# A change to a kernel

A Trainium2 kernel in raw Bass. Each change is traced through the code before it is run; then its result is given, and at the end why.

## The inputs

From the reference program:

~~~python
D_MODEL = 1024
BATCH = 1
SEQ = 512
DEPTH = 2
HEAD_DIM = 64
GROUP_HEADS = 4
GROUP_WIDTH = GROUP_HEADS * HEAD_DIM
N_MIXERS = 4
MIX_WIDTH = N_MIXERS * GROUP_WIDTH
DIFF_HALF = HEAD_DIM // 2
MLSTM_CHUNK = 64
MLSTM_CONV = 4
HGRN_KEY = 64
HGRN_CHUNK = 16
NSA_KV_DIM = HEAD_DIM
CMP_LEN = 32
CMP_STRIDE = 16
SEL_BLOCK = 64
SEL_TOPK = 16
WINDOW = 512
Q_BLOCK = 128
N_GROUPS = 4
EXPERTS_PER_GROUP = 8
TOPK_IN_GROUP = 2
D_EXPERT = 256
EPS = 1e-6
NEG_INF = -1e30
LB_FLOOR = 1e-30
F32 = jnp.float32
IN_WIDTHS = (
    GROUP_WIDTH, GROUP_WIDTH, GROUP_WIDTH,
    GROUP_WIDTH, GROUP_WIDTH, GROUP_WIDTH, GROUP_HEADS, GROUP_HEADS, GROUP_WIDTH,
    GROUP_HEADS * HGRN_KEY, GROUP_HEADS * HGRN_KEY, GROUP_WIDTH, GROUP_WIDTH,
    GROUP_WIDTH, 6 * NSA_KV_DIM, 3 * GROUP_HEADS,
)
IN_COLS = sum(IN_WIDTHS)
kernel_name = "hymba_style_diffattn_mlstm_hgrn2_nsa_hmoe"
~~~

The reference program's inputs, by name, type and shape:

~~~text
x: float32 [1, 512, 1024]
norm_mix: float32 [2, 1024]
norm_ffn: float32 [2, 1024]
w_in: float32 [2, 1024, 3476]
w_out: float32 [2, 1024, 1024]
diff_q_gain: float32 [2, 32]
diff_k_gain: float32 [2, 32]
diff_lambda: float32 [2, 4, 32]
diff_sub_gain: float32 [2, 4, 64]
mlstm_conv: float32 [2, 4, 512]
mlstm_gate_bias: float32 [2, 2, 4]
mlstm_out_gain: float32 [2, 4, 64]
hgrn_lower_bounds: float32 [2, 256]
hgrn_out_gain: float32 [2, 4, 64]
nsa_cmp_pos: float32 [2, 2, 32, 64]
nsa_cmp_w1: float32 [2, 2, 2048, 64]
nsa_cmp_w2: float32 [2, 2, 64, 64]
nsa_q_gain: float32 [2, 64]
nsa_k_gain: float32 [2, 3, 64]
nsa_out_gain: float32 [2, 4, 64]
moe_w_group: float32 [2, 1024, 4]
moe_b_group: float32 [2, 4]
moe_w_expert: float32 [2, 1024, 32]
moe_b_expert: float32 [2, 32]
moe_w_gate: float32 [2, 4, 8, 1024, 256]
moe_w_up: float32 [2, 4, 8, 1024, 256]
moe_w_down: float32 [2, 4, 8, 256, 1024]
~~~

## The kernel

This version passes the check below. Parts that the changes do not touch are left out, as marked.

~~~python
import math
from contextlib import ExitStack
import numpy as np
import concourse.bass as bass
from concourse import mybir
F32 = mybir.dt.float32
I32 = mybir.dt.int32
ALU = mybir.AluOpType
ACT = mybir.ActivationFunctionType
AX = mybir.AxisListType
LAYERS, SEQ, DIM = 2, 512, 1024
P = 128
NC = SEQ // P
# ... lines 14 to 18 left out
EPS = 1e-6
NEG = -1e30
CMP_LEN, CMP_STRIDE = 32, 16
NCMP = (SEQ - CMP_LEN) // CMP_STRIDE + 1
# ... lines 23 to 49 left out
C_NM, C_NF, C_CONV, C_POS, C_LB, C_GB, C_QK, C_OG, CW = 0, 8, 16, 32, 64, 68, 70, 75, 83
K_ID, K_LVL, K_CAUS, K_CMPB, K_CMPV, K_SEG, K_IOTA = (
    0, 128, 896, 1024, 1520, 1644, 2156)
K_SLOT, K_BLK, K_THR, K_UP, K_FOLD, K_TOK, K_BASE, K_HALF, K_OOB, K_MASK, K_WAIT, KW_ALL = (
# ... lines 54 to 63 left out
ITERS, COL, UNITS, OUT_OF = [], [], [], []
# ... lines 65 to 77 left out
UNIT_OF = {i: n for n, u in enumerate(UNITS) for i in u}
LAST = [k not in OUT_OF[n + 1:] for n, k in enumerate(OUT_OF)]
# ... lines 80 to 88 left out
TABW = BLOCKS + 4
OUTSIDE = 8192
SECOND = 1024
# ... lines 92 to 98 stand in the diff
    out = []
    for k in range(len(UNITS) + 6):
# ... lines 101 to 115 left out
def psum_plan():
# ... lines 117 to 126 left out
    for l in range(LAYERS):
# ... lines 128 to 132 left out
        for g, parts in enumerate(PROJ):
# ... lines 134 to 187 left out
class Steps:
    def __init__(self, eng, own):
        self.eng, self.own, self.n = eng, own, {}
    def count(self, ins, sem):
        ins.then_inc(sem, 1)
        self.n[id(sem)] = self.n.get(id(sem), 0) + 1
        return self.n[id(sem)]
    def then(self, ins, sem=None):
        sem = self.own if sem is None else sem
        self.eng.wait_ge(sem, self.count(ins, sem))
def build(nc, d, out):
    ctx = ExitStack()
    with ctx:
# ... lines 201 to 204 left out
        X = sb("X", [P, NC, DIM])
        K = sb("K", [P, KW_ALL])
        R = sb("R", [P, RW])
        C = sb("C", [P, CW])
# ... lines 209 to 218 left out
        tok = area(0, [NC, DIM])
# ... lines 220 to 222 left out
        bias = area(29776, [8, 512])
# ... lines 224 to 252 left out
        U = M[:, 2048:4096].rearrange("p (a v i) -> p a v i", a=2, v=HD)
# ... lines 254 to 261 left out
        wdn = [area(a, [2, DIM]) for a in (4096, 10240, 29776, 13392, 35920, 37968, 15440)]
        h2n = area(23632, [2, DIM])
        h2T = area(21584, [KD, 2 * P])
        gi = area(12288, [TABW]).bitcast(I32)
        si = area(12340, [TABW]).bitcast(I32)
# ... lines 267 to 286 left out
        yc = area(25680, [NC, 2 * DIM])
        ident = K[:, K_ID:K_ID + P]
        caus = K[:, K_CAUS:K_CAUS + P]
        index = sb("index", [P, 2, 2], I32)
# ... lines 291 to 293 left out
        def small(*shape):
            n = int(np.prod(shape))
            v = st[:, at_st[0]:at_st[0] + n]
            at_st[0] += n
            if len(shape) == 2:
                v = v.rearrange("p (a b) -> p a b", a=shape[0])
            if len(shape) == 3:
                v = v.rearrange("p (a b c) -> p a b c", a=shape[0], b=shape[1])
            return v
        Hd, posb, Kc, KcT, Vc = small(NCMP), small(2), small(2, HD), small(2, CW32), small(HEADS, HD)
        nmax, psumcol, fac = small(len(ITERS)), small(len(ITERS)), small(len(ITERS))
        ms, rs = small(152), small(152)
        mgain = small(5)
        lam4, lam = small(2), small(1)
        cmx, cfac = small(16), small(16)
        gcol = small(2, NC, HEADS)
        mden = small(NC)
# ... lines 311 to 316 stand in the diff
        rx = (rx0, rx1)
        group_logits = Hv.rearrange("p c (g e) -> p c g e", g=GROUPS)
        rank, blk, quot = (small(2 * NC) for _ in range(3))
        ebf = small(TABW)
        which = small(2 * NC)
        wait = small(TABW)[0:1, :].bitcast(I32)
        oblk8 = small(2 * NC, EXPERTS)
        tmp = oblk8[:, 0:HEADS, :].rearrange("p a b -> p (a b)")
# ... lines 325 to 331 stand in the diff
        full = [sem(f"bank_full{i}") for i in range(8)]
# ... lines 333 to 337 left out
        moe = [{n: sem(f"{n}_{l}") for n in """tr_full tr_copied gu_full silu_done act_ready turned_full actT_ready
            y_full y_copied gather0 gather1 scatter0 scatter1 gather_index scatter_index""".split()
                + [f"{n}{i}" for n in ("gu_in", "dn_in") for i in range(RING)]}
               for l in range(LAYERS)]
        h_rows = nc.dram_tensor("h_rows", (2 * SEQ, 512), F32, kind="Internal").ap()
        m_rows = nc.dram_tensor("m_rows", (HEADS, SEQ), F32, kind="Internal").ap()
        x_rows = nc.dram_tensor("x_rows", (SEQ, DIM), F32, kind="Internal").ap()
# ... lines 345 to 350 left out
        def filled(ins, key):
            ins.then_inc(full[at[key][0]], 1)
# ... lines 353 to 356 left out
        def release(ins, key):
            ins.then_inc(free[at[key][0]], 1)
# ... lines 359 to 361 left out
        def x_ready(eng, l, c=NC - 1):
            if l:
                eng.wait_ge(s["x_new"], NC * (l - 1) + c + 1)
            else:
                eng.wait_ge(x_in[c], 16)
        def out_done(eng, l, u):
            if LAST[u]:
                ready(eng, (l,) + OUT_OF[u])
            else:
                eng.wait_ge(s["o_done"], INNER[-1] * l + INNER[u])
        def y_columns(v, m):
            a = (104, 120, 80, 136)[m]
            return v[:, a:a + 16].rearrange("p (c h) -> p c h", c=NC)
        def pairs(eng, l):
            eng.wait_ge(s["count_ready"], l + 1)
            return eng.value_load(ebt[0:1, BLOCKS:BLOCKS + 1], min_val=1, max_val=(BLOCKS - PEEL) // 2)
# ... lines 378 to 408 left out
        def _(sp):
            for c in range(NC):
                sp.dma_start(X[:, c, :], d["x"][P * c:P * (c + 1), :]).then_inc(x_in[c], 16)
# ... lines 412 to 456 left out
            def park(l):
                for c in range(NC):
                    for j in range(2):
                        copied(sp, (l, "wo", c, j))
                    sp.dma_start(x_rows[P * c:P * (c + 1), :], X[:, c, :]).then_inc(s["x_out"], 16)
# ... lines 462 to 464 left out
            def load_second(l):
# ... lines 466 to 471 left out
                sp.wait_ge(s["route_ready"], l + 1)
                down(l, 5, 1, fixed(5), None)
            def load_experts(l):
# ... lines 475 to 481 left out
                with sp.Fori(0, more) as turn:
                    for u in range(2):
                        e = turn * 2 + (PEEL + u)
                        x = bass.ds(sp.value_load(ebt[0:1, bass.ds(e, 1)], min_val=0, max_val=EXPERTS - 1), 1)
                        emptied = sp.value_load(wait[0:1, bass.ds(e, 1)], min_val=PEEL - RING + 1, max_val=BLOCKS)
                        gate_up(l, e, u, x, emptied)
                        down(l, e, u, x, emptied)
                sp.wait_ge(m["y_full"], PEEL - 4)
                if l + 1 < LAYERS:
                    load_in(l + 1, 0)
                sp.wait_ge(m["gu_full"], PEEL)
                sp.dma_start(X[:, :, :], x_rows.rearrange("(c p) n -> p c n", p=P)).then_inc(s["x_back"], 16)
                sp.wait_ge(m["tr_copied"], more * 2 + (PEEL + 1))
                if l + 1 < LAYERS:
                    load_parameters(l + 1)
                for u in range(2):
                    sp.wait_ge(m[f"scatter{u}"], more * 16 + 8 * PEEL)
# ... lines 499 to 537 left out
            for c in range(NC):
                x_ready(sp, LAYERS, c)
                sp.dma_start(out[P * c:P * (c + 1), :], X[:, c, :]).then_inc(s["out_done"], 16)
            sp.wait_ge(s["out_done"], 16 * NC)
        @block.tensor
        def _(pe):
# ... lines 544 to 551 left out
            def input_turned(l, c):
                pe.wait_ge(s["h_ready"], NC * l + c + 1)
# ... lines 554 to 600 left out
            def compress_keys(l):
                t = take(pe, (l, "ck"))
                pe.wait_ge(s["ck_n"], l + 1)
# ... lines 604 to 613 left out
            def attend(l):
                prob = scratch(l)
                for kind, i in attention_order():
                    if kind == "cp":
                        pe.wait_ge(s["cs_p"], l + 1)
# ... lines 619 to 628 left out
                    elif kind == "T":
                        u = UNITS[i]
                        if len(u) == 2:
                            pe.wait_ge(s["mixed"], MIXED[-1] * l + MIXED[i])
                        else:
                            pe.wait_ge(s["exp_done"], len(ITERS) * l + u[0] + 1)
                        for j in range(ITERS[u[0]][1] + 1):
                            last = pe.transpose(t[:, j * P:(j + 1) * P], prob[:, u[0] % RUN, j * P:(j + 1) * P], ident)
                    elif kind == "O":
# ... lines 638 to 648 left out
                        else:
                            last.then_inc(s["o_done"], 1)
# ... lines 651 to 787 left out
            def experts(l):
# ... lines 789 to 799 left out
                def down(e, u, n):
                    static = isinstance(e, int)
# ... lines 802 to 813 left out
                def step(e, u, n):
                    static = isinstance(e, int)
# ... lines 816 to 844 left out
                pe.wait_ge(m["gather1"], more * 16 + (8 * PEEL + 16))
            pe.wait_ge(s["const_in"], 16)
            for l in range(LAYERS):
# ... lines 848 to 899 left out
                pe.wait_ge(s["qkn_ready"], l + 1)
# ... lines 901 to 946 left out
        def _(pool):
            last_h_row, last_y_row = pool.to_reg(2 * SEQ - 1), pool.to_reg(4 * SEQ - 1)
            for l in range(LAYERS):
# ... lines 950 to 956 left out
                def column(table, i, e, u, sig, n):
                    pool.tensor_copy(index[:, i, u:u + 1], table[:, bass.ds(e, 1)]).then_inc(m[sig], 1)
                    done = pool.to_reg(n)
                    pool.wait_ge(s["route_ready"], l + 1)
                    pool.wait_ge(m[sig], done)
                    return index[:, i, u:u + 1]
                def gather(e, u):
                    static = isinstance(e, int)
                    pool.wait_ge(s["route_ready"], l + 1)
                    if not static or e >= 2:
                        pool.wait_ge(m["tr_full"], e - 1)
                    at_row = gi[:, e:e + 1] if static else column(gi, 0, e, u, "gather_index", e - (PEEL + 1))
                    pool.indirect_dma_start(
                        out=hg[:, u, :], out_offset=None, in_=h_rows,
                        in_offset=bass.IndirectOffsetOnAxis(ap=at_row, axis=0),
                        bounds_check=last_h_row, oob_is_err=False).then_inc(m[f"gather{u}"], 16)
# ... lines 973 to 980 stand in the diff
                        bounds_check=last_y_row, oob_is_err=False).then_inc(m[f"scatter{u}"], 16)
# ... lines 982 to 988 left out
                for u in range(2):
                    scatter(more * 2 + (PEEL - 2 + u), u)
# ... lines 991 to 999 stand in the diff
            def input_copied(l, c):
                t = ready(act, (l, "ht", c, 0))
                for k in range(4):
                    ins = act.activation(hT[:, k, c * P:(c + 1) * P], t[:, k * P:(k + 1) * P], ACT.Copy,
                                         scale=C[:, C_NM + k:C_NM + k + 1])
                release(ins, (l, "ht", c, 0))
            def rows_norm(l, c):
                for j in range(2):
# ... lines 1008 to 1020 stand in the diff
                    .then_inc(s["h2_ready"], 1)
            def root(l, u, a):
                act.wait_ge(s["mean"], ROOTS * l + u + 1)
                act.activation(a, a, ACT.Sqrt).then_inc(s["root"], 1)
            def evens(l, name, col, tiles=range(0, KD, 2)):
                for k in tiles:
                    t = ready(act, (l, name, k))
                    release(act.activation(hT[:, k, :], t[:, :], ACT.Copy, scale=C[:, col + k:col + k + 1]),
                            (l, name, k))
            def qk_tiles(l, k):
                t = ready(act, (l, "qk", k))
                for where, gain in QK_COPIES[k]:
                    ins = act.activation(qk_tile(where), t[:, :], ACT.Copy, scale=gain_column(gain))
                release(ins, (l, "qk", k))
            def copies(l, g, first, end):
                for kind, a, n, what, c in TILES[g][first:end]:
                    key = ptile(l, g, kind, what, c)
                    t = ready(act, key)
                    if kind == "n":
                        ins = act.activation(Pn[:, c, what:what + n], t[:, 0:n], ACT.Copy)
                    elif what[0] == "m":
                        ins = act.activation(mraw[:, int(what[1]), 3:], t[:, :], ACT.Copy)
                    else:
                        ins = act.activation(hqf[:, int(what[1]), :], t[:, :], ACT.Copy)
                    release(ins, key)
            def gates(l, a, n):
                act.activation(Pn[:, :, a:a + n], Pn[:, :, a:a + n], ACT.Sigmoid).then_inc(s["gsig"], 1)
            def experts(l):
# ... lines 1049 to 1055 left out
                def step(e, u, _):
                    static = isinstance(e, int)
                    act.wait_ge(m["gu_full"], e + 1)
                    if not static or e >= 2:
                        act.wait_ge(m["act_ready"], e - 1)
                    act.activation(sil[:, u, :], psum[2 + u][0:SLOTS, 0:FF], ACT.Silu).then_inc(m["silu_done"], 1)
                    if e >= 1 if static else u:
                        outputs(e - 1, 1 - u)
                    if e == PEEL - 1 if static else u:
# ... lines 1065 to 1076 stand in the diff
                    if c:
                        input_copied(l, c - 1)
# ... lines 1079 to 1088 left out
                act.activation(kk[:, :, :], hqf[:, 2:4, :], ACT.Sigmoid, scale=-1.0).then_inc(s["hsig"], 1)
                for j in range(2):
                    t = ready(act, (l, "ch", j))
                    r = slice(HD * j, HD * (j + 1))
                    sc.then(act.activation(posb[r, j:j + 1], t[r, NCMP:NCMP + 1], ACT.Copy))
                    o, hidden = Hd[r, :], t[r, 0:NCMP]
                    if j:
                        o = Hv[r, :, 0:NCMP]
                        hidden = hidden.rearrange("p (o n) -> p o n", o=1).to_broadcast([HD, HEADS, NCMP])
                    release(act.activation(o, hidden, ACT.Gelu_apprx_tanh, bias=posb[r, j:j + 1]), (l, "ch", j))
# ... lines 1099 to 1105 left out
                act.activation(hq, hq, ACT.Silu).then_inc(s["hsig"], 1)
                def level(lev):
# ... lines 1108 to 1114 stand in the diff
                level(3)
                copies(l, G_CI, 2, 3)
# ... lines 1117 to 1131 left out
                for j in range(P // HB):
                    t = ready(act, (l, "hu", j))[:, :].rearrange("p (a c v) -> p a v c", a=2, c=NC)
                    if j < P // HB - 1:
                        ins = act.activation(U[:, :, :, j + 1::4], t, ACT.Copy)
                    else:
                        ins = act.activation(U[:, :, :, 4::4], t[:, :, :, 0:NC - 1], ACT.Copy)
                    release(ins, (l, "hu", j))
# ... lines 1139 to 1153 left out
                sc.then(act.activation(gMt[:, :], gMt[:, :], ACT.Exp))
                act.activation(gMt[:, :], gMt[:, :], ACT.Ln, bias=1.0).then_inc(s["gate_b"], 1)
                copies(l, G_AQ, 1, 4)
                copied(act, (l, "gc"))
                act.activation(gcol[:, 1], gcol[:, 1], ACT.Exp, scale=-1.0).then_inc(s["en_d"], 1)
                def head(h):
                    for c in range(NC):
# ... lines 1161 to 1163 left out
                        if i >= 2:
                            act.wait_ge(s["w_ready"], NC * HEADS * l + i - 1)
# ... lines 1166 to 1184 stand in the diff
                        n = (ITERS[i][1] + 1) * P
                        copied(act, (l, "S", i))
# ... lines 1187 to 1189 left out
                        act.activation(prob[:, i % RUN, 0:n], negS[:, i % RUN, 0:n], ACT.Exp, scale=-1.0,
                                       bias=nmax[:, a:a + 1], accum_out=psumcol[:, a:a + 1]).then_inc(s["exp_done"], 1)
                    if k == 4:
                        act.wait_ge(s["cs_x"], l + 1)
                        act.activation(Sc, Sc, ACT.Exp).then_inc(s["cs_e"], 1)
                    if k >= 3:
                        u = k - 3
                        n = (ITERS[UNITS[u][0]][1] + 1) * P
                        t = ready(act, (l, "T", u))
# ... lines 1199 to 1208 stand in the diff
                for i in range(2):
                    act.wait_ge(s["rt_x"], 2 * l + i + 1)
                    a = rx[i]
# ... lines 1212 to 1214 left out
        def _(dve):
            sv = Steps(dve, s["dve_own"])
            then = sv.then
# ... lines 1218 to 1229 stand in the diff
                release(mul(hT[:, 4:8, c * P:(c + 1) * P], t[:, :].rearrange("p (k n) -> p k n", k=4),
                            C[:, C_NM + 4:C_NM + 8].rearrange("p (k o) -> p k o", o=1).to_broadcast([P, 4, P])),
                        (l, "ht", c, 1))
            def rows_norm(l, c):
                t = ready(dve, (l, "h2", c, 1))
                if c >= 2:
                    dve.wait_ge(s["routed"], 2 * l + c - 1)
# ... lines 1237 to 1245 stand in the diff
                    t = ready(dve, (l, name, k))
                    release(dve.tensor_scalar(hT[:, k, :], t[:, :], C[:, col + k:col + k + 1], None, ALU.mult),
                            (l, name, k))
            def qk_tiles(l, k):
                t = ready(dve, (l, "qk", k))
                for where, gain in QK_COPIES[k]:
                    ins = dve.tensor_scalar(qk_tile(where), t[:, :], gain_column(gain), None, ALU.mult)
                release(ins, (l, "qk", k))
            def masked_gains(l):
                dve.tensor_scalar(mgain[:, 0:4], K[:, K_MASK:K_MASK + 4], C[:, C_QK:C_QK + 1], HALF ** -0.5,
                                  ALU.mult, ALU.mult)
                then(dve.tensor_scalar(mgain[:, 4:5], C[:, C_QK + 2:C_QK + 3], HD ** -0.5, None, ALU.mult))
            def position_sums(l):
# ... lines 1259 to 1261 left out
                dve.tensor_reduce(posw[:, :, :], posx.rearrange("p j i m -> p j m i"), AX.X, ALU.add) \
                    .then_inc(s["pos_sum"], 1)
            def compress_inputs(l):
                key = (l, "pt", "kv")
                dve.memset(Hv[:, :, NCMP:], 0.0)
                t = ready(dve, key)
                for j in range(2):
                    src = t[HD * j:HD * (j + 1), :]
                    dve.tensor_copy(kcT[0:HD, j, :], src)
                    ins = dve.tensor_copy(kcT[HD:P, j, 0:SEQ - 1], src[:, 1:])
                release(ins, key)
            def mul(o, a, c):
                return dve.tensor_tensor(o, a, c, ALU.mult)
            def squares_of(parts):
                for a, n, o in parts:
                    last = mul(tok[:, :, o:o + n], Pn[:, :, a:a + n], Pn[:, :, a:a + n])
                then(last)
            def sums_of(parts):
                for o, n, w, a in parts:
                    g = n // w
                    last = dve.tensor_reduce(ms[:, a:a + NC * g].rearrange("p (c g) -> p c g", c=NC),
                                             tok[:, :, o:o + n].rearrange("p c (g w) -> p c g w", w=w),
                                             AX.X, ALU.add)
                then(last)
            def query_squares(l):
                projected(dve, l, (G_DQ, G_AQ))
                squares_of(((AQ, 512, 0), (DQ, GW, 512)))
                sums_of(((0, 512, HALF, 0), (512, GW, HD, 64)))
# ... lines 1290 to 1296 stand in the diff
                    mul(tok[:, :, o:o + n].rearrange("p c (g w) -> p c g w", w=w),
                        Pn[:, :, a:a + n].rearrange("p c (g w) -> p c g w", w=w),
                        rs[:, r:r + NC * g].rearrange("p (c g o) -> p c g o", c=NC, o=1).to_broadcast([P, NC, g, w]))
            def key_squares(l):
                projected(dve, l, (G_KS,))
                squares_of(((KS, HD, 768), (KW, HD, 896)))
                sums_of(((768, HD, HD, 96), (896, HD, HD, 100)))
# ... lines 1304 to 1310 stand in the diff
                        last = mul(tok[:, :, o + HD * i:o + HD * (i + 1)], Pn[:, :, a:a + HD],
                                   rs[:, r:r + NC].rearrange("p (c o) -> p c o", o=1).to_broadcast([P, NC, HD]))
                last.then_inc(s["qkn_ready"], 1)
            def differential_lambda_exponents(l):
                v = R[:, R_LAM:R_LAM + 4 * HALF].rearrange("p (a b w) -> p a b w", a=2, b=2)
                then(mul(tmp[:, 0:2 * HALF].rearrange("p (a w) -> p a w", a=2), v[:, :, 0, :], v[:, :, 1, :]))
                dve.tensor_reduce(lam4, tmp[:, 0:2 * HALF].rearrange("p (a w) -> p a w", a=2), AX.X, ALU.add) \
# ... lines 1318 to 1322 left out
            def compress_squares(l):
                t = ready(dve, (l, "cc", 0))
                release(dve.tensor_copy(Kc[0:NCMP, 0, :], t[0:NCMP, 0:HD]), (l, "cc", 0))
# ... lines 1326 to 1330 left out
                then(mul(tmp[0:NCMP, 0:HD], Kc[0:NCMP, 0, :], Kc[0:NCMP, 0, :]))
                then(dve.tensor_reduce(ms[0:NCMP, 0:1], tmp[0:NCMP, 0:HD], AX.X, ALU.add))
# ... lines 1333 to 1339 stand in the diff
                last.then_inc(s["ck_n"], 1)
            def compress_keys(l):
                t = ready(dve, (l, "ck"))
                for o in range(2):
                    ins = dve.tensor_scalar(KcT[:, o, 0:NCMP], t[:, 0:NCMP], K[:, K_MASK + 4 + o:K_MASK + 5 + o], None,
                                            ALU.mult)
                release(ins, (l, "ck"))
            def compressed_scores(l):
                bc = K[:, K_CMPB:K_CMPB + 16 * NCMP].rearrange("p (a n) -> p a n", n=NCMP)
                dve.memset(ScP[:, :, NCMP:], 0.0)
                t = ready(dve, (l, "cs", 0))
                release(dve.tensor_tensor(Sc, t[:, :].rearrange("p (a n) -> p a n", n=CW32)[:, :, 0:NCMP], bc, ALU.add),
                        (l, "cs", 0))
                copied(dve, (l, "cs", 0))
                then(dve.tensor_reduce(cmx[:, :], Sc, AX.X, ALU.max))
                dve.tensor_tensor(Sc, Sc,
                                  cmx.rearrange("p (a o) -> p a o", o=1).to_broadcast([P, 16, NCMP]),
                                  ALU.subtract).then_inc(s["cs_x"], 1)
            def compressed_probabilities(l):
                dve.wait_ge(s["cs_e"], l + 1)
                dve.wait_ge(s["gsig"], 3 * (l + 1))
                then(dve.tensor_reduce(cfac[:, :], Sc, AX.X, ALU.add))
# ... lines 1362 to 1365 left out
                V4 = K[:, K_CMPV:K_CMPV + NC * NCMP].rearrange("p (c o n) -> p c o n", c=NC, o=1)
                then(mul(S4, S4, V4.to_broadcast([P, NC, HEADS, NCMP])))
                mul(Sc, Sc, cfac.rearrange("p (a o) -> p a o", o=1).to_broadcast([P, 16, NCMP])) \
                    .then_inc(s["cs_p"], 1)
# ... lines 1370 to 1377 left out
            def attend(l):
                dve.wait_ge(s["bias_in"], 16 * (l + 1))
                prob = scratch(l)
                def negated(i):
# ... lines 1382 to 1384 left out
                    if i >= RUN:
                        dve.wait_ge(s["exp_done"], len(ITERS) * l + i - RUN + 1)
                    release(dve.tensor_tensor_reduce(
                        out=negS[:, i % RUN, 0:n], in0=t[:, 0:n], in1=bias[:, MAPS[m][4], SEQ - n:SEQ],
                        scale=-1.0, scalar=3e38, op0=ALU.add, op1=ALU.min, accum_out=nmax[:, COL[i]:COL[i] + 1]),
                        (l, "S", i))
                def mix(i):
                    n = (ITERS[i][1] + 1) * P
                    dve.wait_ge(s["exp_done"], len(ITERS) * l + i + 2)
# ... lines 1394 to 1396 left out
                    then(dve.scalar_tensor_tensor(f, f, lam, psumcol[:, a:a + 1], ALU.mult, ALU.mult))
                    dve.scalar_tensor_tensor(prob[:, i % RUN, 0:n], prob[:, (i + 1) % RUN, 0:n], f, prob[:, i % RUN, 0:n],
                                             ALU.mult, ALU.add).then_inc(s["mixed"], 1)
# ... lines 1400 to 1427 left out
                for k in range(len(UNITS) + 6):
# ... lines 1429 to 1434 left out
                    if k == 7:
# ... lines 1436 to 1442 stand in the diff
                        compressed_outputs(l)
# ... lines 1444 to 1453 left out
            def convolve(l):
                projected(dve, l, (G_M,))
                for j in range(4):
                    for i in range(4):
                        w = C[:, C_CONV + 4 * i + j:C_CONV + 4 * i + j + 1]
                        src = mraw[:, i, j:j + SEQ]
                        if j == 0:
                            last = dve.tensor_scalar(mqk[:, i, :], src, w, None, ALU.mult)
                        else:
                            last = dve.scalar_tensor_tensor(mqk[:, i, :], src, w, mqk[:, i, :], ALU.mult, ALU.add)
# ... lines 1464 to 1466 left out
            def gate_rows(l):
# ... lines 1468 to 1474 left out
                dve.scalar_tensor_tensor(gMt[:, :], gM[:, :], -1.0, gM[:, :], ALU.mult, ALU.min).then_inc(s["gate_a"], 1)
                dve.wait_ge(s["gate_b"], l + 1)
                then(dve.scalar_tensor_tensor(gM[:, :], gM[:, :], 0.0, gMt[:, :], ALU.min, ALU.subtract))
                then(dve.tensor_tensor_scan(gMt[:, :], K[0:HEADS, K_IOTA + PER_GROUP - 1:K_IOTA + PER_GROUP].to_broadcast([HEADS, SEQ]), gM[:, :], 0.0,
                                            ALU.mult, ALU.add))
# ... lines 1480 to 1551 left out
            def hgrn_gates(l):
# ... lines 1553 to 1562 left out
                dve.tensor_scalar(Xe[:, :, :], Xe[:, :, :], LN_SPLIT, 1.0, ALU.mult, ALU.min).then_inc(s["hF"], 1)
                dve.wait_ge(s["hF"], l + 1)
            def hgrn_levels(l):
# ... lines 1566 to 1615 left out
                for hp in range(2):
                    last = dve.tensor_tensor_scan(M[:, 1024 * hp:1024 * (hp + 1)],
                                                  M[:, 25680 + 1024 * hp:25680 + 1024 * (hp + 1)],
                                                  M[:, 2048 + 1024 * hp:2048 + 1024 * (hp + 1)],
                                                  0.0, ALU.mult, ALU.add)
                last.then_inc(s["hst"], 1)
            def y_squares(l, m, first=0, heads=HEADS):
# ... lines 1623 to 1625 left out
                then(dve.tensor_reduce(y_columns(ms, m)[:, :, first:first + heads],
                                       q.rearrange("p c (h w) -> p c h w", w=HD), AX.X, ALU.add))
            def y_mean(m, first=0, heads=HEADS):
                v = y_columns(ms, m)[:, :, first:first + heads]
                dve.tensor_scalar(v, v, 1.0 / HD, EPS, ALU.mult, ALU.add).then_inc(s["mean"], 1)
            def y_scaled(m, first=0, heads=HEADS):
                y = Y[m][:, :, HD * first:HD * (first + heads)].rearrange("p c (h w) -> p c h w", w=HD)
# ... lines 1633 to 1639 stand in the diff
                                       ALU.mult))
                y_scaled(0)
                y_scaled(3, 0, 2).then_inc(s["y_ready"], 1)
            def hgrn_gated(l):
# ... lines 1644 to 1650 stand in the diff
                t = ready(dve, (l, "rt"))
                dve.wait_ge(s["rows_scale"], NC * (l + 1))
# ... lines 1653 to 1660 left out
                def first_best(v, n, best, hot):
                    then(dve.tensor_reduce(best, v, AX.X, ALU.max))
                    then(dve.tensor_tensor(hot, v, col(best, n), ALU.is_equal))
                    then(mul(hot, hot, desc[:, :, PER_GROUP - n:].to_broadcast([P, NC, n])))
                    then(dve.tensor_reduce(rmark, hot, AX.X, ALU.max))
                    then(dve.tensor_tensor(hot, hot, col(rmark, n), ALU.is_equal))
                first_best(rt[:, :, 0:GROUPS], GROUPS, rbest, ghot)
                dve.tensor_tensor(rx[0], rt[:, :, 0:GROUPS], col(rbest, GROUPS), ALU.subtract).then_inc(s["rt_x"], 1)
                gh4 = ghot.rearrange("p c (g o) -> p c g o", o=1).to_broadcast([P, NC, GROUPS, PER_GROUP])
                then(mul(group_logits[:, :, :, :], rt[:, :, GROUPS:].rearrange("p c (g e) -> p c g e", g=GROUPS), gh4))
                then(dve.tensor_reduce(l8, group_logits[:, :, :, :].rearrange("p c g e -> p c e g"), AX.X, ALU.add))
                first_best(l8, PER_GROUP, rbest, hot1)
                then(dve.scalar_tensor_tensor(l8, hot1, -3e38, l8, ALU.mult, ALU.add))
                first_best(l8, PER_GROUP, rsecond, hot2)
                dve.tensor_tensor(rx[1], rsecond, rbest, ALU.subtract).then_inc(s["rt_x"], 1)
                for i, hot in enumerate((hot1, hot2)):
# ... lines 1677 to 1684 left out
                then(dve.tensor_reduce(which, oblk8, AX.X, ALU.add))
                dve.wait_ge(s["rt_e"], 2 * (l + 1))
                dve.tensor_reduce(gprob, rx[0], AX.X, ALU.add)
                then(dve.tensor_scalar(rbest, rx[1], 1.0, None, ALU.add))
                dve.reciprocal(gprob, gprob)
                then(dve.reciprocal(rbest, rbest))
                then(mul(gprob, gprob, rbest))
                then(mul(rx[1], rx[1], gprob))
# ... lines 1693 to 1733 left out
                then(dve.tensor_reduce(ebf[0:1, EXPERTS:BLOCKS], eb, AX.X, ALU.add))
# ... lines 1735 to 1738 left out
                then(dve.tensor_reduce(ebf[0:1, BLOCKS:BLOCKS + 1], rtmp[0:1, 0:more // 2 - 1], AX.X, ALU.add))
# ... lines 1740 to 1745 left out
                dve.tensor_scalar(absent, v, 0.5, K[:, K_OOB:K_OOB + 1], ALU.is_lt, ALU.mult)
                then(dve.tensor_scalar(second, v, float(SECOND) + 0.5, None, ALU.is_gt))
                release(dve.scalar_tensor_tensor(row, second, -float(SECOND), v, ALU.mult, ALU.add), (l, "rb"))
                copied(dve, (l, "rb"))
                dve.tensor_scalar(second, second, 2.0, K[:, K_HALF:K_HALF + 1], ALU.mult, ALU.subtract)
                then(dve.tensor_scalar(row, row, 2.0, K[:, K_BASE:K_BASE + 1], ALU.mult, ALU.add))
                dve.tensor_tensor(tab[:, 3, :], row, absent, ALU.add)
                then(dve.scalar_tensor_tensor(second, row, 2.0, second, ALU.mult, ALU.add))
                then(dve.tensor_tensor(second, second, absent, ALU.add))
                dve.tensor_copy(gi, tab[:, 3, :])
                dve.tensor_copy(si, second).then_inc(s["route_ready"], 1)
            def experts(l):
# ... lines 1758 to 1761 left out
                def tokens(e, u):
                    static = isinstance(e, int)
                    dve.wait_ge(m["tr_full"], e + 1)
                    if not static or e >= 2:
# ... lines 1766 to 1769 left out
                def step(e, u, _):
# ... lines 1771 to 1776 left out
                    if not isinstance(e, int) or e >= 2:
                        dve.wait_ge(m["y_full"], e - 1)
# ... lines 1779 to 1807 stand in the diff
                differential_lambda_exponents(l)
                lower_bound_exponents(l)
# ... lines 1810 to 1843 left out
                def add_out(c, j):
                    t = ready(dve, (l, "wo", c, j))
                    x = X[:, c, 512 * j:512 * j + 512]
# ... lines 1847 to 1857 left out
                rows_norm(l, NC - 1)
# ... lines 1859 to 1865 stand in the diff
    p = np.arange(P)
# ... lines 1867 to 1878 left out
    dist = tokens - (CMP_STRIDE * np.arange(NCMP) + CMP_LEN - 1)[None, None, :]
# ... lines 1880 to 1882 left out
    k[:, K_CMPB:K_CMPB + 16 * NCMP] = cb.reshape(P, -1)
    k[:, K_CMPV:K_CMPV + NC * NCMP] = v.reshape(P, -1)
# ... lines 1885 to 1897 left out
    k[:, K_WAIT:K_WAIT + TABW] = np.where(turn < PEEL + 2, np.maximum(turn - RING + 1, 0), turn - 1)
# ... lines 1899 to 1903 left out
def _layout(v):
    rows = np.concatenate([v[n].reshape(LAYERS, -1) for n in (
        "nsa_k_gain", "moe_b_group", "moe_b_expert", "diff_lambda")], 1)
    cols = np.zeros((LAYERS, P, CW), np.float32)
    for l in range(LAYERS):
# ... lines 1909 to 1912 left out
        cols[l, :, C_LB:C_LB + 4] = v["hgrn_lower_bounds"].reshape(LAYERS, 2, P).transpose(2, 0, 1).reshape(P, 4)
# ... lines 1914 to 1938 left out
~~~

## The check

Each version is built for the chip and then run in the instruction-level simulator with its race detector on. The run must end, and the outputs must be finite and agree with the reference within bounds. A version can fail by a data race, a semaphore race, a deadlock, NaN or inf, wrong values, a read of memory that it has not written, or a refusal by the build. The simulator fills memory that was never written with NaN and refuses most reads of bytes that still belong to an earlier tile.

## Change 1, to the kernel above

~~~diff
--- before.py
+++ after.py
@@ -92,7 +92,7 @@
 PEEL = 32
 RING = 7
 WOFF = [0, 512, 896, 1152]
-ROOTS = 15
+ROOTS = 7
 def halves(l):
     return (1, 0) if (l * LOADS + len(W_IN)) % 2 else (0, 1)
 def attention_order():
@@ -311,6 +311,7 @@
         lbx, lbs, lbc = small(2, 2), small(2, 2), small(4, 2)
         dec = small(2, NB)
         nopcell, Hv = small(1), small(HEADS, CW32)
+        small_eps, rooted = small(1), small(1)
         rbest, rsecond, rmark, gprob, rx1 = (small(NC) for _ in range(5))
         ghot, rx0 = small(NC, GROUPS), small(NC, GROUPS)
         hot1, hot2, l8 = (small(NC, PER_GROUP) for _ in range(3))
@@ -325,7 +326,7 @@
         posw = oblk8[:, HEADS:2 * HEADS, :].rearrange("p (j a) b -> p j (a b)", j=2)
         assert at_st[0] <= ST
         names = """h_scale routed count_ready pos_sum m_out m_in x_out x_back wr_ready hg_zero rows_scale h2_ready sel_ready ob_ready route_ready x_new const_in par_in w1_in bias_in wr_in out_done
-            act_own dve_own ss mean root h_ready qkn_ready ck_n cs_x cs_e cs_p mixed gsig exp_done o_done
+            act_own dve_own in_root row_root eps_set mean root h_ready qkn_ready ck_n cs_x cs_e cs_p mixed gsig exp_done o_done
             lam_d lam_e conv_m silu_m gate_a gate_b gate_r en_d vm_ready md me w_ready
             lb_a lb_b hsig hF hln hx he hqk hst hq_in u_zero y_ready rt_x rt_e""".split()
         s = {n: sem(n) for n in names}
@@ -973,8 +974,9 @@
                 def scatter(e, u):
                     static = isinstance(e, int)
                     pool.wait_ge(s["route_ready"], l + 1)
+                    at_row = si[:, e:e + 1] if static else column(si, 1, e, u, "scatter_index", e - (PEEL - 3))
                     pool.wait_ge(m["y_copied"], e + 1)
-                    at_row = si[:, e:e + 1] if static else column(si, 1, e, u, "scatter_index", e - (PEEL - 3))
+                    pool.wait_ge(s["route_ready"], l + 1)
                     pool.indirect_dma_start(
                         out=y_rows, out_offset=bass.IndirectOffsetOnAxis(ap=at_row, axis=0),
                         in_=ysb[:, u, :], in_offset=None,
@@ -991,9 +993,12 @@
         @block.scalar
         def _(act):
             sc = Steps(act, s["act_own"])
+            def mean_root(a, sig):
+                act.activation(a, a, ACT.Sqrt, scale=1.0 / DIM, bias=small_eps).then_inc(s[sig], 1)
             def square(l, c):
                 x_ready(act, l, c)
-                act.activation(tok[:, c, :], X[:, c, :], ACT.Square, accum_out=ms[:, c:c + 1]).then_inc(s["ss"], 1)
+                sc.then(act.activation(tok[:, c, :], X[:, c, :], ACT.Square, accum_out=ms[:, c:c + 1]))
+                mean_root(ms[:, c:c + 1], "in_root")
             def scaled(l, c):
                 act.wait_ge(s["h_scale"], NC * l + c + 1)
                 act.activation(tok[:, c, :], X[:, c, :], ACT.Copy, scale=rs[:, c:c + 1]).then_inc(s["h_ready"], 1)
@@ -1008,13 +1013,13 @@
                     copied(act, (l, "wo", c, j))
                 if c >= 2:
                     act.wait_ge(h2_out[c - 2], 16 * (l + 1))
-                act.activation(h2n[:, c % 2, :], X[:, c, :], ACT.Square, accum_out=ms[:, c:c + 1]).then_inc(s["ss"], 1)
+                sc.then(act.activation(h2n[:, c % 2, :], X[:, c, :], ACT.Square, accum_out=ms[:, c:c + 1]))
                 t = ready(act, (l, "h2", c, 0))
                 if c >= 2:
                     act.wait_ge(s["routed"], 2 * l + c - 1)
                 release(act.activation(h2T[:, 0:4, c % 2 * P:(c % 2 + 1) * P], t[:, :].rearrange("p (k n) -> p k n", k=4),
                                        ACT.Copy), (l, "h2", c, 0))
-                root(l, 11 + c, ms[:, c:c + 1])
+                mean_root(ms[:, c:c + 1], "row_root")
                 act.wait_ge(s["rows_scale"], NC * l + c + 1)
                 act.activation(h2n[:, c % 2, :].rearrange("p (k q) -> p k q", k=KD),
                                X[:, c, :].rearrange("p (q k) -> p k q", k=KD), ACT.Copy, scale=rs[:, c:c + 1]) \
@@ -1065,12 +1070,11 @@
                         outputs(e, u)
                 blocks(act, more, step)
             act.wait_ge(s["const_in"], 16)
+            act.wait_ge(s["eps_set"], 1)
             for l in range(LAYERS):
-                square(l, 0)
+                act.activation(rooted, small_eps, ACT.Sqrt)
                 for c in range(NC):
-                    root(l, c, ms[:, c:c + 1])
-                    if c + 1 < NC:
-                        square(l, c + 1)
+                    square(l, c)
                     scaled(l, c)
                     if c == 1:
                         act.wait_ge(s["par_in"], 32 * (l + 1))
@@ -1108,7 +1112,7 @@
                     act.wait_ge(s["hx"], (LEVELS + 1) * l + lev)
                     act.activation(Xe[:, :, :], Xe[:, :, :], ACT.Exp).then_inc(s["he"], 1)
                 level(1)
-                root(l, 4, ms[0:NCMP, 0:1])
+                root(l, 0, ms[0:NCMP, 0:1])
                 copies(l, G_CI, 0, 1)
                 level(2)
                 copies(l, G_CI, 1, 2)
@@ -1166,19 +1170,19 @@
                         act.activation(E[:, c % 2, 0:n], D[:, c % 2, 0:n], ACT.Exp, scale=-1.0).then_inc(s["me"], 1)
                 head(0)
                 copies(l, G_KS, 0, 2)
-                root(l, 5, ms[:, 0:96])
+                root(l, 1, ms[:, 0:96])
                 head(1)
                 copies(l, G_KS, 2, 4)
                 head(2)
                 copies(l, G_AV, 0, 2)
-                root(l, 6, ms[:, 96:104])
+                root(l, 2, ms[:, 96:104])
                 head(3)
                 copies(l, G_AV, 2, 4)
                 projected(act, l, (G_KS,))
                 gates(l, DG, 12)
                 for k in range(0, KD, 2):
                     qk_tiles(l, k)
-                root(l, 7, ms[:, 120:136])
+                root(l, 3, ms[:, 120:136])
                 prob = scratch(l)
                 for k in range(len(UNITS) + 3):
                     for i in UNITS[k] if k < len(UNITS) else ():
@@ -1199,10 +1203,10 @@
                         if u >= 4:
                             out_done(act, l, u - 4)
                         release(act.activation(probT[:, u % 4, 0:n], t[:, 0:n], ACT.Copy), (l, "T", u))
-                root(l, 8, y_columns(ms, 3)[:, :, 0:2])
-                root(l, 9, ms[:, 104:120])
+                root(l, 4, y_columns(ms, 3)[:, :, 0:2])
+                root(l, 5, ms[:, 104:120])
                 evens(l, "yt", C_OG, (4, 5, 2, 3, 0, 1))
-                root(l, 10, y_columns(ms, 3)[:, :, 2:4])
+                root(l, 6, y_columns(ms, 3)[:, :, 2:4])
                 evens(l, "yt", C_OG, (6,))
                 for c in range(NC):
                     rows_norm(l, c)
@@ -1218,12 +1222,8 @@
             def inv_root(l, u, a):
                 dve.wait_ge(s["root"], ROOTS * l + u + 1)
                 then(dve.reciprocal(rs[:a.shape[0], 0:a.shape[1]], a))
-            def input_mean(l, c):
-                dve.wait_ge(s["ss"], 2 * NC * l + c + 1)
-                dve.tensor_scalar(ms[:, c:c + 1], ms[:, c:c + 1], 1.0 / DIM, EPS, ALU.mult, ALU.add) \
-                    .then_inc(s["mean"], 1)
             def input_scale(l, c):
-                dve.wait_ge(s["root"], ROOTS * l + c + 1)
+                dve.wait_ge(s["in_root"], NC * l + c + 1)
                 dve.reciprocal(rs[:, c:c + 1], ms[:, c:c + 1]).then_inc(s["h_scale"], 1)
             def input_copied(l, c):
                 t = ready(dve, (l, "ht", c, 1))
@@ -1237,9 +1237,7 @@
                 release(dve.tensor_copy(h2T[:, 4:8, c % 2 * P:(c % 2 + 1) * P], t[:, :].rearrange("p (k n) -> p k n", k=4)),
                         (l, "h2", c, 1))
                 a = ms[:, c:c + 1]
-                dve.wait_ge(s["ss"], NC * (2 * l + 1) + c + 1)
-                dve.tensor_scalar(a, a, 1.0 / DIM, EPS, ALU.mult, ALU.add).then_inc(s["mean"], 1)
-                dve.wait_ge(s["root"], ROOTS * l + 12 + c)
+                dve.wait_ge(s["row_root"], NC * l + c + 1)
                 dve.reciprocal(rs[:, c:c + 1], a).then_inc(s["rows_scale"], 1)
             def odds(l, name, col, tiles=range(1, KD, 2)):
                 for k in tiles:
@@ -1290,7 +1288,7 @@
                 dve.tensor_scalar(ms[:, 0:64], ms[:, 0:64], 1.0 / HALF, EPS, ALU.mult, ALU.add)
                 dve.tensor_scalar(ms[:, 64:96], ms[:, 64:96], 1.0 / HD, EPS, ALU.mult, ALU.add).then_inc(s["mean"], 1)
             def query_scale(l):
-                dve.wait_ge(s["root"], ROOTS * l + 6)
+                dve.wait_ge(s["root"], ROOTS * l + 2)
                 then(dve.reciprocal(rs[:, 0:96], ms[:, 0:96]))
                 for a, n, w, o, r in ((AQ, 512, HALF, 0, 0), (DQ, GW, HD, 512, 64)):
                     g = n // w
@@ -1304,7 +1302,7 @@
                 dve.tensor_scalar(ms[:, 96:104], ms[:, 96:104], 1.0 / HD, EPS, ALU.mult, ALU.add) \
                     .then_inc(s["mean"], 1)
             def key_scale(l):
-                dve.wait_ge(s["root"], ROOTS * l + 7)
+                dve.wait_ge(s["root"], ROOTS * l + 3)
                 then(dve.reciprocal(rs[:, 96:104], ms[:, 96:104]))
                 for a, o, r in ((KS, 768, 96), (KW, 896, 100)):
                     for i in range(2):
@@ -1333,7 +1331,7 @@
                 dve.tensor_scalar(ms[0:NCMP, 0:1], ms[0:NCMP, 0:1], 1.0 / HD, EPS, ALU.mult, ALU.add) \
                     .then_inc(s["mean"], 1)
             def compress_norm(l):
-                inv_root(l, 4, ms[0:NCMP, 0:1])
+                inv_root(l, 0, ms[0:NCMP, 0:1])
                 for i in (1, 0):
                     last = dve.scalar_tensor_tensor(Kc[0:NCMP, i, :], Kc[0:NCMP, 0, :], rs[0:NCMP, 0:1],
                                                     R[0:NCMP, R_NK:R_NK + HD], ALU.mult, ALU.mult)
@@ -1436,7 +1434,7 @@
                         compressed_probabilities(l)
                     if k == 10:
                         compressed_turned(l)
-                        dve.wait_ge(s["root"], ROOTS * l + 8)
+                        dve.wait_ge(s["root"], ROOTS * l + 4)
                         then(dve.reciprocal(rs[:, 120:136], ms[:, 120:136]))
                         y_scaled(1).then_inc(s["y_ready"], 1)
                     if k == 13:
@@ -1633,7 +1631,7 @@
                 f = y_columns(rs, m)[:, :, first:first + heads]
                 return mul(y, y, f.rearrange("p c (h o) -> p c h o", o=1).to_broadcast([P, NC, heads, HD]))
             def first_outputs_scaled(l):
-                dve.wait_ge(s["root"], ROOTS * l + 10)
+                dve.wait_ge(s["root"], ROOTS * l + 6)
                 dve.reciprocal(y_columns(rs, 3)[:, :, 0:2], y_columns(ms, 3)[:, :, 0:2])
                 then(dve.reciprocal(rs[:, 104:120], ms[:, 104:120]))
                 then(dve.tensor_scalar(rs[:, 104:120], rs[:, 104:120], 1.0 - (0.8 - 0.6 * math.exp(-0.3 * l)), None,
@@ -1644,7 +1642,7 @@
                 dve.wait_ge(s["gsig"], 3 * l + 2)
                 then(mul(Y[2], Y[2], Pn[:, :, CG:CG + GW]))
             def output_norms(l):
-                dve.wait_ge(s["root"], ROOTS * l + 11)
+                dve.wait_ge(s["root"], ROOTS * l + 7)
                 then(dve.reciprocal(y_columns(rs, 3)[:, :, 2:4], y_columns(ms, 3)[:, :, 2:4]))
                 y_scaled(3, 2, 2).then_inc(s["y_ready"], 1)
             def route(l):
@@ -1779,29 +1777,31 @@
                     dve.tensor_copy(actT[:, u, :], psum[4 + u][:, 0:P]).then_inc(m["actT_ready"], 1)
                 tokens(0, 0)
                 blocks(dve, more, step)
-            def combine(l, c):
+            def combine_first(l, c):
                 dve.wait_ge(s["x_back"], 16 * (l + 1))
                 dve.wait_ge(yc_in[c], 16 * (l + 1))
-                for j, w in enumerate((gprob, rx[1])):
-                    ins = dve.scalar_tensor_tensor(X[:, c, :], yc[:, c, DIM * j:DIM * (j + 1)], w[:, c:c + 1],
-                                                   X[:, c, :], ALU.mult, ALU.add)
-                    if j == 0:
-                        then(ins)
-                ins.then_inc(s["x_new"], 1)
+                then(dve.scalar_tensor_tensor(X[:, c, :], yc[:, c, 0:DIM], gprob[:, c:c + 1],
+                                              X[:, c, :], ALU.mult, ALU.add))
+            def combine_second(l, c):
+                dve.scalar_tensor_tensor(X[:, c, :], yc[:, c, DIM:2 * DIM], rx[1][:, c:c + 1],
+                                         X[:, c, :], ALU.mult, ALU.add).then_inc(s["x_new"], 1)
+            dve.memset(small_eps, EPS).then_inc(s["eps_set"], 1)
             then(dve.memset(KcT[:, :, NCMP:], 0.0))
             dve.wait_ge(s["const_in"], 16)
             for l in range(LAYERS):
                 if l:
-                    combine(l - 1, 0)
+                    combine_first(l - 1, 0)
+                    combine_second(l - 1, 0)
                 for c in range(NC):
                     if l and c + 1 < NC:
-                        combine(l - 1, c + 1)
-                    input_mean(l, c)
+                        combine_first(l - 1, c + 1)
+                    input_scale(l, c)
+                    if l and c + 1 < NC:
+                        combine_second(l - 1, c + 1)
                     if c == 1:
                         dve.wait_ge(s["par_in"], 32 * (l + 1))
                     if c:
                         input_copied(l, c - 1)
-                    input_scale(l, c)
                 input_copied(l, NC - 1)
                 dve.memset(mraw[:, :, 0:3], 0.0)
                 masked_gains(l)
@@ -1859,7 +1859,8 @@
                 route(l)
                 experts(l)
             for c in range(NC):
-                combine(LAYERS - 1, c)
+                combine_first(LAYERS - 1, c)
+                combine_second(LAYERS - 1, c)
 _NAMED = ["x", "w_in", "w_out", "nsa_cmp_w1", "nsa_cmp_w2", "moe_w_group", "moe_w_expert",
           "moe_w_gate", "moe_w_up", "moe_w_down"]
 def _constants():
~~~

### Trace

1. The hunks in order.
- `ROOTS` goes 15 to 7.
- `small_eps` and `rooted` each take one float of `st`.
- The semaphore `ss` leaves the names. `in_root`, `row_root` and `eps_set` join.
- Pool `scatter`: the index copy through `column` into `index[:, 1, u]` moves above the `y_copied` wait, and a second `route_ready` wait follows that wait.
- ACT `mean_root` is new. `square` and `rows_norm` take the root on ACT from `ms[:, c]`, after an `act_own` wait.
- The ACT input loop is reordered, with an `eps_set` wait and a root into `rooted`.
- ACT `root` indices 4..10 become 0..6.
- DVE loses `input_mean` and the row mean. Its waits on `root` are renumbered.
- `combine` splits in two around `input_scale`. The tail calls both halves.

2. Space: the part of `st` in use grows by 8 bytes per partition. The asserted limit `ST` is left out, and the growth is small.

3. Counts of `mean` and `root`. The old indices were 0..3 input, 4 compress, 5 queries, 6 keys, 7 to 10 outputs and 11..14 rows. Removing eight leaves seven, 0..6. `root(l, u, a)` waits `mean >= 7l+u+1`, and the eight removed `mean` increments match the eight removed roots. On DVE: query 6 to 2 (u=1), key 7 to 3 (u=2), k==10 8 to 4 (u=3), first outputs 10 to 6 (u=5), norms 11 to 7 (u=6). `inv_root` with u=0 waits 7l+1. For l=1 the last wait is 14, and ACT has then made 14 increments. All agree.

4. New operands. `small_eps` is a `[P,1]` SBUF column. The Trainium skill, under ScalarE: Activation LUTs, lets ACTIVATE take a per-partition pointer bias and computes func(scale*in+bias). The result is sqrt(sum/1024 + 1e-6), the old value. `dve.memset(small_eps, EPS).then_inc(s["eps_set"], 1)` is the first DVE instruction printed there, and ACT waits `eps_set >= 1` before the first use. `rooted` is written and never read in printed lines.

5. Is the sum complete when the root reads it? `sc.then(act.activation(... accum_out=ms[:, c:c + 1]))` waits for its own increment before `mean_root`. The root then increments `in_root` to 4l+c+1, which is exactly what `input_scale` waits for. For rows, `row_root` also reaches 4l+c+1. l=0 c=0 gives 1, l=0 c=3 gives 4, and l=1 c=3 gives 8. Each name has one incrementing engine, so the waits are unambiguous.

6. Reuse of `ms` and `rs` columns. ACT `scaled` waits `h_scale` from the reciprocal that read `ms[:, c]`, and `rows_norm` waits `rows_scale` likewise. The next layer's square of column c therefore follows the DVE read. DVE writes `rs[:, c]` only after the root, and that root follows ACT's earlier reader in engine order with an own-semaphore wait between. Closed.

7. Does the input loop deadlock at l=1? DVE runs both halves for tile 0, so `x_new` = 5 - 4 = 1. ACT squares 0 and raises `in_root` to 5. DVE runs first(1), waits 5, scales, then runs second(1), so `x_new` = 2. ACT `scaled(0)` takes `h_scale` 5 and goes on to square(1), which needs `x_new` 2. At c=2 DVE runs first(3), waits 7, then runs second(3), and only then `input_copied(1)`. That copy needs PE's transpose of tile 1, whose `h_ready` ACT gave before. At c=3 no combine remains. The cycle never closes.

8. The two halves of `combine` write the same `X[:, c, :]`. `combine_first` ends in `then(...)`, so the second half reads finished data, and only the second raises `x_new`. `input_scale` between them touches `rs` and `ms` only. The final tail gives 8 in total, matching `x_ready(sp, LAYERS, 3)`.

9. Scatter in the peeled trips: for e=0..29 `at_row = si[:, e:e+1]`, a slice with no instruction, so the swap changes nothing there. The DMA still follows `y_copied >= e+1`.

10. Dynamic trips. `"scatter_index", e - (PEEL - 3)` gives 1 at e=30, so e=30 is the first dynamic scatter. e=30 uses slot `index[:, 1, 0]`, e=31 uses `index[:, 1, 1]`, and e=32 uses `index[:, 1, 0]` again. The RAW side holds: `pool.wait_ge(m[sig], done)` precedes the DMA.

11. Is the write side of slot 0 ordered at e=32? The reader is the indirect DMA of scatter 30, with `ap=at_row` on `index[:, 1, 0:1]`, signalled only by `scatter0`. Before the change the copy stood after `wait_ge(m["y_copied"], 33)`. Output 32 goes into `ysb[:, 0, :]`, the same buffer scatter 30 reads, so its writer has to wait for `scatter0` before it. That wait is in ACT lines left out, but the passing code must keep scatter 30's read of `ysb[:, 0]` clear of that write. So `y_copied >= 33` carried scatter 30's completion to Pool, and the index slot was covered by the same edge.

12. In the new order `pool.tensor_copy(index[:, 1, 0:1], si[...])` for e=32 is issued before that wait. Which waits lie between DMA 30 and it? Scatter 31 waits `y_copied >= 32`, meaning output 31, which concerns slot 1 and scatter 29. A gather of block 35 would wait `tr_full >= 34`, the transposes of block 33. Those precede block 32's down projection and its copied output, so they cannot carry the edge from `scatter0` that gates output 32. `route_ready` was met long before. `scatter_index` and `gather_index` count Pool's own copies. No printed wait on `scatter0` stands in Pool. The loop's lines 982 to 988 are left out, but the helpers' own waits are visible.

13. Does Pool's order cover it instead? The Trainium skill, under DMA: Bandwidth & Descriptors, says the ordering an author has is the completion semaphore, and a DMA's work runs beyond its issue. The offsets are probably consumed while the Q7 cores build descriptors, but the skill does not say when the offset column is released. The GPSIMD reference adds that consecutive Pool instructions are not a barrier between cores. Descriptor generation uses a pair of cores, while the copy is done by all eight, each on its own 16 partitions, so cores 2 to 7 could overwrite offsets for partitions 32 and up. The second `route_ready` wait guards only the tables. The suspicion stays open in the direction of a race.

14. The gather side for comparison: `tr_full >= e-1` stands before `column(gi, 0, ...)`, so gather e-2 has landed before `index[:, 0, u]` is overwritten. Scatter had the equivalent through `y_copied` and now lacks it.

15. Weighing: the root, semaphore and combine rewrites trace clean. The one unordered pair is Pool's write of `index[:, 1, u]` for scatter e against scatter e-2's read of the same column, first at e=32. If the detector holds a DMA's offset operand until completion, it reports this on the first dynamic reuse. If it treats the offset read as finished at issue, the version passes. The forecast is a data race, with real room for a pass.

Verdict before the run: it fails with a data race (chance of passing: 45 in 100).

### Result

The version failed with a data race.

~~~text
RaceCondition: Single-core race (core 0)
WRITE(index) without proper synchronization with prior op READ(index) that updates scatter0_0 to 256, but this WRITE only waited on scatter0_0 >= 240.
Prior Instruction I-7018 :  PL DMACopy wait:S[route_ready]>=1 out=[dt.float32@y_rows_set:[[512, 2048], [1, 512]]] in=[dt.float32@area_set+24656:[[44112, 128], [1, 512]], dt.int32@index_set+2:[[4, 128], [1, 1]], R[Pool_val_2047_6742]] queue=qPoolDynamic mode=Copy oob_is_err=False cce_op=AluOpType.bypass single_packet=False ant_dge_precooked=False  update:S[scatter0_0]+=16
Current Instruction I-7053 :  PL TensorCopy out=[dt.int32@index_set+2:[[4, 128], [1, 1]]] in=[dt.int32@area_set:R[Pool_tmp_7060][[44112, 128], [1, 1]]]  update:S[scatter_index_0]++1
~~~

## Trying a fix

Steps 11 and 12 found this fault. The READ is scatter 30's offset operand at `index_set+2`, the sixteenth DMA on `scatter0_0`, hence 256. The WRITE is scatter 32's copy; its 240 covers only through scatter 28. The copy needs the `y_copied` wait before it again.

~~~diff
--- before.py
+++ after.py
@@ -975,6 +975,6 @@
                     static = isinstance(e, int)
                     pool.wait_ge(s["route_ready"], l + 1)
+                    pool.wait_ge(m["y_copied"], e + 1)
                     at_row = si[:, e:e + 1] if static else column(si, 1, e, u, "scatter_index", e - (PEEL - 3))
-                    pool.wait_ge(m["y_copied"], e + 1)
                     pool.wait_ge(s["route_ready"], l + 1)
                     pool.indirect_dma_start(
~~~

At e=32 Pool waits `y_copied >= 33` before the copy. Output 32 reuses `ysb[:, 0, :]`, so its writer likely waited for `scatter0 >= 256`; the passing kernel relied on this order. The later `route_ready` wait stays and is already met. No count or space changes. The remaining risk is a hidden fault in layer 1, where the split `combine` and the ACT roots first run after the experts; their counts trace clean, so a pass is likely. Chance of passing: 86 in 100.

The patched version passed the check.

The run confirms that `y_copied` before the index copy orders it for the checker; the patched version was not run on a chip. The writer of `ysb` stands in left-out lines, so the forecast's wait on `scatter0` there remains an inference. The patch cures the fault, but gives up the early index copy and its overlap with the `y_copied` wait. The second `route_ready` wait stays and adds nothing. Gather, as printed, needs no mending.

## Why change 1 failed

The rule, as the checker applies it in the message: with no drain between, an indirect DMA's offset column counts as being read until its full semaphore increment is observed, directly or through a wait that carries it. Before the change, the `y_copied` wait ahead of the index copy carried that completion to Pool, likely through the left-out writer of `ysb`.

Harm on a chip is unclear. By inference, not run, copy 31's awaited completion on all eight cores may mean that scatter 30's descriptors are already built.

The trace in hindsight. The forecast was right, by the real cause, and steps 11 and 12 decided it. Step 13 was incomplete: it let cores 2 to 7 run ahead without weighing the wait on copy 31's completion. Step 11 rested on the left-out writer of `ysb`, and step 13 guessed at when offsets are read; the result settles that the checker holds them to completion, not what the chip does. The root counts and the split `combine` are cleared for the checker, since the patched version keeps them and passed.

To carry over. When a write into a reused buffer is moved above a wait, check whether that wait was also what carried the completion of the DMA that last read the same bytes, its offset operand included.
